# Order of weight loads into the four-slot staging pool around the start of `drive`, where the seven-product projections overlap the memory key/value projections

A Trainium2 kernel in Tile, reviewed for correctness before it was run.

## The reference

~~~python
import jax, jax.numpy as jnp
from jax import lax
import numpy as np
D_MODEL = 1024
BATCH = 1
SEQ = 1024
DEPTH = 1
CHUNK = 64
MEM_LEN = 256
CONV_DIM = D_MODEL
CONV_WIDTH = 3
SB_HEADS = 16
SB_HEAD_DIM = 64
SB_DIM = SB_HEADS * SB_HEAD_DIM
SB_BLOCK = 128
X_HEADS = 4
X_HEAD_DIM = 256
X_DIM = X_HEADS * X_HEAD_DIM
N_BRANCH = 3
D_FF = 4 * D_MODEL
EPS = 1e-6
IN_SPLITS = [CONV_DIM, CONV_DIM, CONV_DIM, SB_DIM, SB_DIM, SB_DIM, X_DIM, N_BRANCH * D_MODEL]
IN_COLS = int(sum(IN_SPLITS))
kernel_name = "hybrid_conv_stickbreaking_memxattn_block"
def rms_norm(x, g):
    xf = x.astype(jnp.float32)
    y = xf * lax.rsqrt(jnp.mean(xf * xf, axis=-1, keepdims=True) + EPS)
    return (y * g.astype(jnp.float32)).astype(x.dtype)
def causal_depthwise_conv(u, w):
    c = u.shape[-1]
    return lax.conv_general_dilated(
        u, w.astype(u.dtype)[:, None, :], window_strides=(1,),
        padding=[(CONV_WIDTH - 1, 0)],
        dimension_numbers=("NWC", "WIO", "NWC"),
        feature_group_count=c)
def stick_breaking_attention(q, k, v):
    seq = q.shape[2]
    scale = q.shape[-1] ** -0.5
    outs = []
    for start in range(0, seq, SB_BLOCK):
        end = start + SB_BLOCK
        qb = q[:, :, start:end]
        kb = k[:, :, :end]
        vb = v[:, :, :end]
        z = jnp.einsum("bhqd,bhkd->bhqk", qb, kb).astype(jnp.float32) * scale
        t_idx = start + jnp.arange(SB_BLOCK)[:, None]
        s_idx = jnp.arange(end)[None, :]
        past = s_idx < t_idx
        log_beta = jax.nn.log_sigmoid(z)
        log_1mb = jnp.where(past, jax.nn.log_sigmoid(-z), 0.0)
        between = lax.cumsum(log_1mb, axis=3, reverse=True) - log_1mb
        a = jnp.where(past, jnp.exp(log_beta + between), 0.0)
        outs.append(jnp.einsum("bhqk,bhkd->bhqd", a.astype(vb.dtype), vb))
    return jnp.concatenate(outs, axis=2)
def memory_cross_attention(xq, mem_n, w_mem_kv, q_norm_g, k_norm_g):
    b, s, _ = xq.shape
    m = mem_n.shape[1]
    q = xq.reshape(b, s, X_HEADS, X_HEAD_DIM)
    kv = mem_n @ w_mem_kv
    k, v = jnp.split(kv, 2, axis=-1)
    k = k.reshape(b, m, X_HEADS, X_HEAD_DIM)
    v = v.reshape(b, m, X_HEADS, X_HEAD_DIM)
    q = rms_norm(q, q_norm_g)
    k = rms_norm(k, k_norm_g)
    scores = jnp.einsum("bqhd,bkhd->bhqk", q, k).astype(jnp.float32) * (X_HEAD_DIM ** -0.5)
    p = jax.nn.softmax(scores, axis=-1).astype(v.dtype)
    o = jnp.einsum("bhqk,bkhd->bqhd", p, v)
    return o.reshape(b, s, X_DIM)
def setup_inputs(seed: int = 0) -> dict:
    key = jax.random.key(seed)
    ks = jax.random.split(key, 20)
    f32 = jnp.float32
    def nrm(k, shape, fan_in):
        return jax.random.normal(k, shape, f32) * (fan_in ** -0.5)
    def gain(k, shape):
        return 1.0 + 0.02 * jax.random.normal(k, shape, f32)
    L = DEPTH
    return {
        "x": jax.random.normal(ks[0], (BATCH, SEQ, D_MODEL), f32),
        "mem": jax.random.normal(ks[1], (BATCH, MEM_LEN, D_MODEL), f32),
        "g_mix": gain(ks[2], (L, D_MODEL)),
        "g_mem": gain(ks[3], (L, D_MODEL)),
        "w_in": nrm(ks[4], (L, D_MODEL, IN_COLS), D_MODEL),
        "conv_w": nrm(ks[5], (L, CONV_WIDTH, CONV_DIM), CONV_WIDTH),
        "w_conv_out": nrm(ks[6], (L, CONV_DIM, D_MODEL), CONV_DIM),
        "w_sb_out": nrm(ks[7], (L, SB_DIM, D_MODEL), SB_DIM),
        "q_norm_g": gain(ks[8], (L, X_HEAD_DIM)),
        "k_norm_g": gain(ks[9], (L, X_HEAD_DIM)),
        "w_mem_kv": nrm(ks[10], (L, D_MODEL, 2 * X_DIM), D_MODEL),
        "w_x_out": nrm(ks[11], (L, X_DIM, D_MODEL), X_DIM),
        "w_out": nrm(ks[12], (L, D_MODEL, D_MODEL), D_MODEL),
        "g_mlp": gain(ks[13], (L, D_MODEL)),
        "w_up": nrm(ks[14], (L, D_MODEL, D_FF), D_MODEL),
        "w_down": nrm(ks[15], (L, D_FF, D_MODEL), D_FF),
    }
def reference(x, mem, g_mix, g_mem, w_in, conv_w, w_conv_out, w_sb_out, q_norm_g,
              k_norm_g, w_mem_kv, w_x_out, w_out, g_mlp, w_up, w_down):
    b, s, d = x.shape
    split_idx = list(np.cumsum(IN_SPLITS)[:-1])
    for l in range(DEPTH):
        h = rms_norm(x, g_mix[l])
        proj = h @ w_in[l]
        c_h, c_b, c_c, sq, sk, sv, xq, gate_pre = jnp.split(proj, split_idx, axis=-1)
        y_conv = (c_b * causal_depthwise_conv(c_c * c_h, conv_w[l])) @ w_conv_out[l]
        to_heads = lambda t: t.reshape(b, s, SB_HEADS, SB_HEAD_DIM).transpose(0, 2, 1, 3)
        o_sb = stick_breaking_attention(to_heads(sq), to_heads(sk), to_heads(sv))
        y_sb = o_sb.transpose(0, 2, 1, 3).reshape(b, s, SB_DIM) @ w_sb_out[l]
        mem_n = rms_norm(mem, g_mem[l])
        y_x = memory_cross_attention(xq, mem_n, w_mem_kv[l], q_norm_g[l], k_norm_g[l]) @ w_x_out[l]
        gates = jax.nn.sigmoid(gate_pre.astype(jnp.float32)).astype(x.dtype)
        gates = gates.reshape(b, s, N_BRANCH, d)
        merged = gates[:, :, 0] * y_conv + gates[:, :, 1] * y_sb + gates[:, :, 2] * y_x
        x = x + merged @ w_out[l]
        h2 = rms_norm(x, g_mlp[l])
        x = x + jnp.square(jax.nn.relu(h2 @ w_up[l])) @ w_down[l]
    return x
_drawn_inputs = setup_inputs
def setup_inputs(seed=0):
    import zlib
    import numpy as np
    out = dict(_drawn_inputs(seed))
    spreads = {}
    factors = {'g_mix': 2.896, 'g_mem': 8.0, 'q_norm_g': 8.0, 'k_norm_g': 8.0, 'g_mlp': 12.154}
    for name, (base, spread) in spreads.items():
        noise = np.random.default_rng([zlib.crc32(name.encode()), seed]).standard_normal(out[name].shape)
        drawn = base * np.exp(spread * noise) if base else spread * noise
        out[name] = __import__('jax').numpy.asarray(drawn.astype(out[name].dtype))
    for name, factor in factors.items():
        out[name] = (out[name] * factor).astype(out[name].dtype)
    return out
~~~

## The kernel before

This version deadlocked:

~~~text
DeadlockException: Deadlock detected!
Tile t_163_843 (needed by I-844, InstMatmult from kernel.py::214) is waiting for a slot of tag 't' of pool 'ps_t' (bufs=2); all of that tag's slots are held by t_146_738, t_147_744.
Tile raw_134_691 (needed by I-692, InstDMACopy from kernel.py::61) is waiting for a slot of tag 'raw' of pool 'rawp' (bufs=4); all of that tag's slots are held by raw_115_592, raw_116_594, raw_132_687, raw_133_689.
If the tiles on a line above must be live at the same time, raise bufs= for their tag or give some of them another tag.
  line 1070, in kernel: with tile.TileContext(nc) as tc:
~~~

Parts that the change does not touch are left out, as marked.

~~~python
from contextlib import ExitStack
import numpy as np
import concourse.bass as bass
import concourse.tile as tile
from concourse import mybir
from concourse.masks import make_identity
from concourse._compat import with_exitstack
F32 = mybir.dt.float32
F32R = mybir.dt.float32r
AF = mybir.ActivationFunctionType
ALU = mybir.AluOpType
AX = mybir.AxisListType
P = 128
T = 1024
D = 1024
M = 256
KT = D // P
NPAIR = 8
NXH = 4
NM = M // P
FF = 4096
NQ = 4
EPS = 1e-6
C_CONV, C_GMIX, C_GMEM, C_GMLP, C_GQ, C_GK, C_N = 0, 24, 32, 40, 48, 50, 52
CT_H, CT_B, CT_C, CT_Q, CT_K, CT_XQ, CT_G = 0, 8, 16, 24, 32, 48, 56
N_PAGES = 40
# ... lines 27 to 29 left out
def block_kernel(ctx, tc, x, mem, small, w_in, w_v, w_kv, w_co, w_so, w_xo, w_out, w_up, w_dn, out):
    nc = tc.nc
    const = ctx.enter_context(tc.tile_pool(name="const", bufs=1))
    rawp = ctx.enter_context(tc.tile_pool(name="rawp", bufs=4))
    whlp = ctx.enter_context(tc.tile_pool(name="whlp", bufs=3))
    pgp = ctx.enter_context(tc.tile_pool(name="pgp", bufs=N_PAGES))
    stp = ctx.enter_context(tc.tile_pool(name="stp", bufs=8))
    hpp = ctx.enter_context(tc.tile_pool(name="hpp", bufs=3))
    ps_d = ctx.enter_context(tc.tile_pool(name="ps_d", bufs=3, space=bass.MemoryType.PSUM))
    ps_z = ctx.enter_context(tc.tile_pool(name="ps_z", bufs=2, space=bass.MemoryType.PSUM))
    ps_t = ctx.enter_context(tc.tile_pool(name="ps_t", bufs=2, space=bass.MemoryType.PSUM))
    ps_o = ctx.enter_context(tc.tile_pool(name="ps_o", bufs=1, space=bass.MemoryType.PSUM))
    dram = ctx.enter_context(tc.tile_pool(name="dram", bufs=1, space=bass.MemoryType.DRAM))
# ... lines 43 to 46 left out
    def page(dt=F32R, shape=(P, 1024)):
        return pgp.tile(list(shape), dt, tag="pg", name=nm("pg"))
    def stat(n):
        return stp.tile([P, n], F32, tag=f"st{n}", name=nm("st"))
    def pd():
        return ps_d.tile([P, 512], F32, tag="d", name=nm("d"))
    def pz():
        return ps_z.tile([P, 512], F32, tag="z", name=nm("z"))
    def pt():
        return ps_t.tile([P, 512], F32, tag="t", name=nm("t"))
    def po():
        return ps_o.tile([P, 512], F32, tag="o", name=nm("o"))
    def load(src):
        raw = rawp.tile([P, 1024], F32, tag="raw", name=nm("raw"))
# ... lines 61 to 69 left out
    def halves(raw, paged=False):
        if paged:
            hl = (page(), page())
        else:
            w = whlp.tile([P, 2, 1024], F32R, tag="whl", name=nm("whl"))
# ... lines 75 to 77 left out
    def unit(src, paged=False):
        return halves(load(src), paged)
    def split(src, hi, lo, scale=None):
        if scale is None:
# ... lines 82 to 96 left out
    ident = const.tile([P, P], F32, name="ident")
    make_identity(nc, ident)
    sm = const.tile([P, C_N], F32, name="sm")
    nc.sync.dma_start(out=sm, in_=small)
    mhalf = const.tile([P, 8], F32, name="mhalf")
    nc.vector.memset(mhalf, -0.5)
    ones = const.tile([P, 1], F32, name="ones")
    nc.vector.memset(ones, 1.0)
    zero = const.tile([P, 1], F32, name="zero")
# ... lines 106 to 126 left out
            tiles.append(t)
        return tiles
    def norm_transpose(rows, dst, gcol):
        n = len(rows) * P
        for k in range(KT):
            tp = pt()
            for i, r in enumerate(rows):
                nc.tensor.transpose(tp[:, i * P : (i + 1) * P], r[:, k * P : (k + 1) * P], ident)
            hi, lo = dst(k)
            split(tp[:, 0:n], hi, lo, scale=sm[:, gcol + k : gcol + k + 1])
            yield
    def run(gen):
        for _ in gen:
            pass
    def chain(*gens):
        for g in gens:
            yield from g
    def fill(gen, n):
        for _ in range(n):
            next(gen, None)
    def weave(a, b, n=1):
        for _ in a:
            fill(b, n)
        run(b)
    def mm3_steps(ps, pairs, cuts=2):
        n = len(pairs)
        for i, ((ah, al), (bh, bl)) in enumerate(pairs):
            nc.tensor.matmul(ps, lhsT=ah, rhs=bh, start=i == 0, stop=False)
            nc.tensor.matmul(ps, lhsT=ah, rhs=bl, start=False, stop=False)
            nc.tensor.matmul(ps, lhsT=al, rhs=bh, start=False, stop=i == n - 1)
            if (i + 1) % (n // cuts) == 0:
                yield
    def project_steps(w, th, done, cuts=2):
        ps = pd()
        yield from mm3_steps(
            ps, [(cut(w, k * P, (k + 1) * P), hx(k, th)) for k in range(KT)], cuts
        )
        done(ps)
    def project(w, th):
        got = []
        for _ in project_steps(w, th, got.append):
            pass
        return got[0]
    order = tc.keep_in_program_order
    def vec(out, a, op, b):
        order(nc.vector.tensor_tensor(out=out, in0=a, in1=b, op=op))
    def act(out, in_, f=AF.Copy, **kw):
        order(nc.scalar.activation(out, in_, f, **kw))
    def flat(t):
        return t.rearrange("p a b -> p (a b)")
    def pair(dt=F32):
        return page(dt, (P, 2, 512))
    owed = []
    def settle():
        while owed:
            lo, src, hi = owed.pop(0)
            vec(lo, src, ALU.subtract, f32v(hi))
    def split_o(src, hi, lo):
        act(hi, src)
        settle()
        owed.append((lo, src, hi))
    def split_pair(t):
        hi, lo = pair(F32R), pair(F32R)
        split_o(flat(t), flat(hi), flat(lo))
        return [(hi[:, j, :], lo[:, j, :]) for j in range(2)]
    def whl_pair(src):
        w = whlp.tile([P, 2, 1024], F32R, tag="whl", name=nm("whl"))
        split_o(src, w[:, 0, :], w[:, 1, :])
        return [cut((w[:, 0, :], w[:, 1, :]), j * 512, j * 512 + 512) for j in range(2)]
    def chain_mm(ps, a, b, first=False, last=False):
        n = len(a)
        settle()
        for i, ((ah, al), (bh, bl)) in enumerate(zip(a, b)):
            go = dict(skip_group_check=not first)
            m_ = nc.tensor.matmul(ps, lhsT=ah, rhs=bh, start=first and i == 0, stop=False, **go)
            if i == 0:
                order(m_)
            nc.tensor.matmul(ps, lhsT=ah, rhs=bl, start=False, stop=False, **go)
            nc.tensor.matmul(ps, lhsT=al, rhs=bh, start=False, stop=i == n - 1, **go)
    class Seconds:
        def __init__(self, gcol, keep=None):
            self.gcol, self.keep = gcol, keep
            self.h = {n: [None] * 4 for n in ("11", "21", "12", "22", "t1", "t2", "t3", "t4")}
            self.raw, self.new, self.p22 = [None] * 4, [None] * 4, None
        def tile(self, rows, k, dst):
            tp = pt()
            for i, r in enumerate(rows):
                nc.tensor.transpose(tp[:, i * P : (i + 1) * P], r[:, k * P : (k + 1) * P], ident)
            nc.scalar.activation(dst, tp, AF.Copy, scale=sm[:, self.gcol + k : self.gcol + k + 1])
        def first(self, rows):
            for kk in range(4):
                raw = self.raw[kk] = pair()
                for j in range(2):
                    self.tile(rows, kk + 4 * j, raw[:, j, :])
                    yield
                hi, lo = pair(F32R), pair(F32R)
                split(flat(raw), flat(hi), flat(lo))
                self.h["11"][kk], self.h["21"][kk] = ((hi[:, j, :], lo[:, j, :]) for j in range(2))
        def second_a(self, rows, kk):
            r0, r1, ta = self.raw[kk], pair(), pair()
            for j in range(2):
                self.tile(rows, kk + 4 * j, r1[:, j, :])
            if self.keep:
                nc.gpsimd.dma_start(out=self.keep[kk // 2][:, kk % 2, :], in_=r1[:, 0, :])
            vec(ta[:, 0, :], r1[:, 0, :], ALU.subtract, r0[:, 0, :])
            vec(ta[:, 1, :], r1[:, 1, :], ALU.subtract, ta[:, 0, :])
            self.h["t1"][kk], self.h["t2"][kk] = split_pair(ta)
            vec(r0[:, 0, :], r1[:, 1, :], ALU.subtract, r1[:, 0, :])
            vec(r0[:, 1, :], r0[:, 1, :], ALU.subtract, ta[:, 1, :])
            self.new[kk] = r1
        def second_b(self, kk):
            self.h["t3"][kk], self.h["t4"][kk] = split_pair(self.raw[kk])
            if kk % 2 == 0:
                self.p22 = pair(F32R), pair(F32R)
            j = kk % 2
            self.h["22"][kk] = tuple(t_[:, j, :] for t_ in self.p22)
            split_o(self.new[kk][:, 1, :], *self.h["22"][kk])
    def col4(w):
        return [cut(w, kk * P, kk * P + P) for kk in range(4)]
    class Unit:
        def __init__(self, s1, s2, sec):
            self.s1_, self.s2_, self.h = s1, s2, sec.h
        def load(self):
            self.r1 = load(self.s1_)
            self.r2 = load(self.s2_)
        def w1(self):
            self.a11, self.a12 = whl_pair(self.r1)
        def w2(self):
            self.sa = pair()
            a21, a22 = self.r2[:, 0:512], self.r2[:, 512:1024]
            vec(self.sa[:, 1, :], a21, ALU.add, a22)
            vec(self.sa[:, 0, :], self.sa[:, 1, :], ALU.subtract, self.r1[:, 0:512])
            self.s2, self.s1 = whl_pair(flat(self.sa))
        def w3(self):
            sb = pair()
            vec(sb[:, 0, :], self.r1[:, 0:512], ALU.subtract, self.r2[:, 0:512])
            vec(sb[:, 1, :], self.r1[:, 512:1024], ALU.subtract, self.sa[:, 0, :])
            self.s3, self.s4 = whl_pair(flat(sb))
        def w4(self):
            w = pair(F32R)
            self.a22 = (w[:, 0, :], w[:, 1, :])
            split_o(self.r2[:, 512:1024], *self.a22)
        def half(self):
            return hpp.tile([P, 512], F32, tag="hp", name=nm("xh"))
        def p1(self):
            self.a, self.x0 = pd(), self.half()
            chain_mm(self.a, col4(self.a11), self.h["11"], first=True)
            act(self.x0, self.a)
        def p2(self):
            c = pz()
            chain_mm(c, col4(self.a12), self.h["21"], first=True, last=True)
            vec(self.dst(0, 0), c, ALU.add, self.x0)
            self.post(0, 0)
        def p6(self):
            chain_mm(self.a, col4(self.s2), self.h["t2"])
            self.xu = pair()
            act(self.xu[:, 0, :], self.a)
        def p5(self):
            self.c = pz()
            chain_mm(self.c, col4(self.s1), self.h["t1"], first=True)
            act(self.xu[:, 1, :], self.c)
        def p7(self):
            chain_mm(self.a, col4(self.s3), self.h["t3"])
            vec(self.dst(1, 1), self.a, ALU.add, self.xu[:, 1, :])
            self.post(1, 1)
        def p3(self):
            chain_mm(self.c, col4(self.s4), self.h["22"], last=True)
            vec(self.dst(0, 1), self.c, ALU.add, self.xu[:, 0, :])
            self.post(0, 1)
        def p4(self):
            chain_mm(self.a, col4(self.a22), self.h["t4"], last=True)
            self.direct(self.a)
        tiles = None
        def dst(self, i, j):
            if self.tiles is None:
                self.tiles = [None, None]
            if self.tiles[i] is None:
                self.tiles[i] = pair()
            return self.tiles[i][:, j, :]
        def post(self, i, j):
            pass
        def direct(self, a):
            act(self.dst(1, 0), a)
        def fin(self):
            pass
    def drive(U, hooks, late=None):
        NU = len(U)
        pairs = [(1, u) for u in range(4)] + [(2, 0), (2, 1), (3, 0), (3, 1)]
        for u in range(2, NU):
            pairs += [(k, u) for k in ((1, 2, 3) if u >= 4 else (2, 3))]
        def prep(n):
            if n < len(pairs):
                k, u = pairs[n]
                getattr(U[u], f"w{k}")()
        def hook(n, i):
            hooks.get((n, i), lambda: None)()
        for u in range(4):
            U[u].r1 = load(U[u].s1_)
        for n in range(2):
            prep(n)
        done = None
        for n, (k, u) in enumerate(pairs):
            un = U[u]
            first, second = ((un.p1, un.p2), (un.p6, un.p5), (un.p7, un.p3))[k - 1]
            final = n == len(pairs) - 1
            if final and late:
                late(0)
            first()
            prep(n + 2)
            if n in (0, 1):
                U[n].r2 = load(U[n].s2_)
            if n + 1 < len(pairs) and pairs[n + 1][0] == 3:
                v = pairs[n + 1][1]
                U[v].w4()
                if v + 2 < NU:
                    U[v + 2].load()
            hook(n, 0)
            if final and late:
                late(1)
            second()
            if done:
                done.fin()
                done = None
            hook(n, 1)
            if k == 3:
                if final and late:
                    late(2)
                un.p4()
                done = un
        done.fin()
    q_scr = [[dram.tile([P, 1024], F32, name=f"qscr_{h}_{d2}") for d2 in range(2)] for h in range(NXH)]
    u_scr = [dram.tile([P, 1024], F32, name=f"uscr_{c}") for c in range(KT)]
    kv_scr = [[dram.tile([P, 1024], F32, name=f"kvscr_{n}_{i}") for i in range(NM)] for n in range(2)]
    h12_scr = [dram.tile([P, 2, 512], F32, name=f"h12scr_{i}") for i in range(2)]
    sec_h = Seconds(C_GMIX, h12_scr)
    def hx(k, th):
        return sec_h.h[("11", "12", "21", "22")[2 * (k // 4) + th]][k % 4]
    kv_w = {}
    def kv_load(cg):
        kv_w[cg] = [load(w_kv[cg, kp]) for kp in range(2)]
    def kv_split(cg):
        kv_w[cg] = [halves(r, kp == 1) for kp, r in enumerate(kv_w[cg])]
    def kv(cg):
        us = kv_w.pop(cg)
        to = kn if cg < 4 else vr
        for i in range(NM):
            ps = pd()[:, 0:256]
            yield from mm3_steps(
                ps,
                [
                    (cut(mem_t[k], i * P, (i + 1) * P), cut(us[k // 4], (k % 4) * 256, (k % 4) * 256 + 256))
                    for k in range(KT)
                ],
                4,
            )
            c0 = (cg % 4) * 256
            nc.scalar.copy(to[i][:, c0 : c0 + 256], ps)
    def k_norm(i):
        ss = stat(4)
        junk = page(F32)
        for h in range(NXH):
            nc.scalar.activation(
                junk[:, h * 256 : h * 256 + 256],
                kn[i][:, h * 256 : h * 256 + 256],
                AF.Square,
                accum_out=ss[:, h : h + 1],
            )
        r = rstd(ss, 4, 256)
        for h in range(NXH):
            nc.vector.tensor_scalar_mul(
                kn[i][:, h * 256 : h * 256 + 256], kn[i][:, h * 256 : h * 256 + 256], r[:, h : h + 1]
            )
        nc.gpsimd.dma_start(out=kv_scr[0][i], in_=kn[i])
    mrows = load_rows(mem, 0, NM)
    kv_load(0)
    kv_load(1)
    xrows = load_rows(x, 0, 4)
    mts = [normed(t) for t in mrows]
    mnt = [(page(), page()) for _ in range(2)]
    mem_t = [cut(mnt[k // 4], (k % 4) * M, (k % 4 + 1) * M) for k in range(KT)]
    kv_split(0)
    run(norm_transpose(mts, lambda k: mem_t[k], C_GMEM))
    kv_split(1)
    kv_load(2)
    kn = [page(F32) for _ in range(NM)]
    run(kv(0))
    rows0 = [normed(t) for t in xrows]
    kv_load(3)
    run(kv(1))
    xrows = load_rows(x, 512, 4)
    kv_split(2)
    weave(sec_h.first(rows0), kv(2))
    kv_split(3)
    kv_load(4)
    rows1 = [normed(t) for t in xrows]
    run(kv(3))
    kv_load(5)
    for i in range(NM):
        k_norm(i)
    del kn
    vr = [page(F32) for _ in range(NM)]
    kv_split(4)
    run(kv(4))
    def kv_late(cg):
        kv_split(cg)
        if cg + 1 < 8:
            kv_load(cg + 1)
        run(kv(cg))
        if cg == 7:
            for i in range(NM):
                nc.gpsimd.dma_start(out=kv_scr[1][i], in_=vr[i])
            pin[0] = False
    class QUnit(Unit):
        def __init__(self, h):
            super().__init__(w_in[CT_XQ + 2 * h], w_in[CT_XQ + 2 * h + 1], sec_h)
            self.to = q_scr[h]
        def fin(self):
            for i in range(2):
                nc.gpsimd.dma_start(out=self.to[i], in_=flat(self.tiles[i]))
    def tap(c, j):
        return sm[:, C_CONV + 3 * c + j : C_CONV + 3 * c + j + 1]
    def taps(c, prod, cv, act, stt):
        act(cv, prod, AF.Copy, scale=tap(c, 2))
        for j in (1, 2):
            stt(
                out=cv[:, j:1024],
                in0=prod[:, 0 : 1024 - j],
                scalar=tap(c, 2 - j),
                in1=cv[:, j:1024],
                op0=ALU.mult,
                op1=ALU.add,
            )
    class HUnit(Unit):
        def __init__(self, c):
            super().__init__(w_in[CT_H + c], w_in[CT_H + c + 1], sec_h)
    class CUnit(Unit):
        def __init__(self, c, hu):
            super().__init__(w_in[CT_C + c], w_in[CT_C + c + 1], sec_h)
            self.c0, self.hu = c, hu
        def fin(self):
            self.cv = []
            for i in range(2):
                prod = flat(self.tiles[i])
                vec(prod, prod, ALU.mult, flat(self.hu.tiles[i]))
                cv = flat(self.hu.tiles[i])
                taps(self.c0 + i, prod, cv, act, lambda **kw: order(nc.vector.scalar_tensor_tensor(**kw)))
                self.cv.append(cv)
            self.tiles = self.hu.tiles = None
    class BUnit(Unit):
        def __init__(self, c, cu):
            super().__init__(w_in[CT_B + c], w_in[CT_B + c + 1], sec_h)
            self.c0, self.cu = c, cu
        def fin(self):
            for i in range(2):
                b = flat(self.tiles[i])
                vec(b, b, ALU.mult, self.cu.cv[i])
                nc.gpsimd.dma_start(out=u_scr[self.c0 + i], in_=b)
            self.cu.cv = self.tiles = None
    units = [QUnit(h) for h in range(NXH)]
    for c in range(2, KT, 2):
        hu = HUnit(c)
        cu = CUnit(c, hu)
        units += [hu, cu, BUnit(c, cu)]
    def a_(kk, cg=None):
        def go():
            sec_h.second_a(rows1, kk)
            if cg:
                kv_late(cg)
        return go
    def b_(sec, kk):
        return lambda: sec.second_b(kk)
    hooks = {(0, 1): a_(0, 5), (1, 0): a_(1), (1, 1): a_(2, 6), (2, 0): a_(3, 7)}
    hooks.update({(4 + kk // 2, kk % 2): b_(sec_h, kk) for kk in range(4)})
    drive(units, hooks)
    h12 = [load(t.rearrange("p a b -> p (a b)")) for t in h12_scr]
    kn = [page(F32) for _ in range(NM)]
    for i in range(NM):
        nc.sync.dma_start(out=kn[i], in_=kv_scr[0][i])
    for kk in range(4):
        if kk % 2 == 0:
            p12 = pair(F32R), pair(F32R)
        j = kk % 2
        sec_h.h["12"][kk] = tuple(t_[:, j, :] for t_ in p12)
        split_o(h12[kk // 2][:, j * 512 : j * 512 + 512], *sec_h.h["12"][kk])
    o_scr = [
        [dram.tile([P, 1024], F32, name=f"oscr_{b}_{k}") for k in range(KT)] for b in range(2)
    ]
    g_scr = [
        [dram.tile([P, 1024], F32, name=f"gscr_{b}_{k}") for k in range(KT)] for b in range(3)
    ]
    v_scr = [dram.tile([P, 4, 1024], F32, name=f"vscr_{c}") for c in range(2)]
    kx_t = [(page(), page()) for _ in range(2)]
    def kx(h, d2):
        dt_ = 2 * h + d2
        return cut(kx_t[dt_ // 4], (dt_ % 4) * M, (dt_ % 4 + 1) * M)
    def k_transpose():
        for dp in range(4):
            tp = pt()
            for d2 in range(2):
                for i in range(NM):
                    nc.tensor.transpose(
                        tp[:, d2 * M + i * P : d2 * M + (i + 1) * P],
                        kn[i][:, (2 * dp + d2) * P : (2 * dp + d2 + 1) * P],
                        ident,
                    )
            yield
            for d2 in range(2):
                hi, lo = kx(dp, d2)
                split(tp[:, d2 * M : d2 * M + M], hi, lo, scale=sm[:, C_GK + d2 : C_GK + d2 + 1])
            yield
    def xq_load(h):
        return {"raw": [load(q_scr[h][d2]) for d2 in range(2)]}
    def xq_split(st):
        st["q"] = [(page(), page()) for _ in range(2)]
        sq = [page(F32) for _ in range(2)]
        for d2 in range(2):
            raw = st["raw"][d2]
            nc.scalar.activation(sq[d2], raw, AF.Square)
            split(raw, *st["q"][d2], scale=sm[:, C_GQ + d2 : C_GQ + d2 + 1])
        nc.gpsimd.tensor_tensor(out=sq[0], in0=sq[0], in1=sq[1], op=ALU.add)
        st["sq"] = sq[0]
    def xq_scale(st):
        sq = st["sq"]
        pss = pt()
        for t in range(8):
            nc.tensor.matmul(
                pss[:, t : t + 1], lhsT=sq[:, t * P : (t + 1) * P], rhs=ones, start=True, stop=True
            )
        r = rstd(pss[:, 0:8], 8, 256)
        st["sc"], st["nsc"] = stat(8), stat(8)
        nc.vector.tensor_scalar_mul(st["sc"], r, 1.0 / 16.0)
        nc.vector.tensor_scalar_mul(st["nsc"], r, -1.0 / 16.0)
    def x_scores(h, st, th):
        q, sc, nsc = st["q"], st["sc"], st["nsc"]
        p = page(F32, (P, 4, M))
        for tp2 in range(2):
            ps = pz()
            for t2 in range(2):
                t = 4 * th + 2 * tp2 + t2
                mm3(
                    ps[:, t2 * M : t2 * M + M],
                    [(cut(q[d2], t * P, (t + 1) * P), kx(h, d2)) for d2 in range(2)],
                )
            t0 = 4 * th + 2 * tp2
            mx = stat(2)
            nc.vector.reduce_max(mx, ps.rearrange("p (a m) -> p a m", a=2), axis=AX.X)
            nb = stat(2)
            nc.vector.tensor_tensor(out=nb, in0=mx, in1=nsc[:, t0 : t0 + 2], op=ALU.mult)
            su = stat(2)
            for t2 in range(2):
                nc.scalar.activation(
                    p[:, 2 * tp2 + t2, :],
                    ps[:, t2 * M : t2 * M + M],
                    AF.Exp,
                    scale=sc[:, t0 + t2 : t0 + t2 + 1],
                    bias=nb[:, t2 : t2 + 1],
                    accum_out=su[:, t2 : t2 + 1],
                )
            rs = stat(2)
            nc.vector.reciprocal(rs, su)
            for t2 in range(2):
                nc.vector.tensor_scalar_mul(p[:, 2 * tp2 + t2, :], p[:, 2 * tp2 + t2, :], rs[:, t2 : t2 + 1])
        return p
    def x_transpose(p):
        pT = (page(), page())
        for i in range(NM):
            tp = pt()
            for t4 in range(4):
                nc.tensor.transpose(tp[:, t4 * P : (t4 + 1) * P], p[:, t4, i * P : (i + 1) * P], ident)
            split(tp, pT[0][:, i * 512 : i * 512 + 512], pT[1][:, i * 512 : i * 512 + 512])
        return pT
    def x_values(h, th, pT):
        for d2 in range(2):
            ps = pd()
            c0 = h * 256 + d2 * P
            mm3(ps, [(cut(vx[i], c0, c0 + P), cut(pT, i * 512, i * 512 + 512)) for i in range(NM)])
            ob = hpp.tile([P, 512], F32, tag="hp", name=nm("ox"))
            nc.scalar.copy(ob, ps)
            nc.gpsimd.dma_start(out=o_scr[1][2 * h + d2][:, th * 512 : th * 512 + 512], in_=ob)
    def v_steps():
        us = [unit(w_v[0, kp], True) for kp in range(4)]
        for cg in range(2):
            un = []
            for j in range(8):
                if cg == 0 and j >= 4:
                    un.append(unit(w_v[1, j - 4], True))
                ps = pd()
                yield from mm3_steps(
                    ps,
                    [
                        (
                            cut(hx(k, j // 4), (j % 4) * P, (j % 4) * P + P),
                            cut(us[k // 2], (k % 2) * 512, (k % 2) * 512 + 512),
                        )
                        for k in range(KT)
                    ],
                )
                vv = hpp.tile([P, 512], F32, tag="hp", name=nm("vv"))
                nc.scalar.copy(vv, ps)
                nc.gpsimd.dma_start(
                    out=v_scr[cg][:, :, j * P : (j + 1) * P], in_=vv.rearrange("p (a e) -> p a e", a=4)
                )
            us = un
    A, B = slice(0, 64), slice(64, 128)
    def sb_qk(p, st):
        ka, kb, la, lb = page(), page(), page(), page()
        w = unit(w_in[CT_K + p])
        for th in range(2):
            s = slice(th * 512, th * 512 + 512)
            def done(ps):
                nc.scalar.copy(ka[A, s], ps[A])
                nc.scalar.copy(kb[B, s], ps[B])
                nc.vector.tensor_tensor(out=la[A, s], in0=ps[A], in1=f32v(ka[A, s]), op=ALU.subtract)
                nc.vector.tensor_tensor(out=lb[B, s], in0=ps[B], in1=f32v(kb[B, s]), op=ALU.subtract)
            yield from project_steps(w, th, done)
        for t_, to, from_ in ((ka, B, A), (kb, A, B), (la, B, A), (lb, A, B)):
            nc.sync.dma_start(out=f32v(t_[to]), in_=f32v(t_[from_]))
        qa, qb = page(), page()
        w = unit(w_in[CT_Q + p])
        for th in range(2):
            s = slice(th * 512, th * 512 + 512)
            def done(ps):
                nc.scalar.copy(qa[A, s], ps[A])
                nc.scalar.copy(qb[B, s], ps[B])
                nc.vector.tensor_tensor(out=qa[B, s], in0=ps[A], in1=f32v(qa[A, s]), op=ALU.subtract)
                nc.vector.tensor_tensor(out=qb[A, s], in0=ps[B], in1=f32v(qb[B, s]), op=ALU.subtract)
            yield from project_steps(w, th, done)
        st.update(q=(qa, qb), k=(ka, kb), kl=(la, lb))
    def sb_v(p):
        raw = load(v_scr[p // 4][:, p % 4, :])
        v = []
        for jh in range(2):
            vt = page(F32R, (P, 4, 2, P))
            to = vt.rearrange("p j h e -> p (j h) e")
            src = raw[:, jh * 512 : jh * 512 + 512].rearrange("p (a e) -> p a e", a=8)
            split(src, to[:, :, 0:64], to[:, :, 64:128])
            v.append(vt)
        return v
    ROWS = ((A, B), (B, A))
    def sb_weights(st, hd, i):
        q, kh, kl = st["q"][hd], st["k"][hd], st["kl"][hd]
        W = (i + 1) * P
        be, eo = page(F32), page(F32)
        ts_ = slice(i * P, (i + 1) * P)
        for c in range(1 + (i >= 4)):
            w = W if i < 4 else W // 2
            cs = slice(w * c, w * c + w)
            z = pz()
            nc.tensor.matmul(z[:, 0:w], lhsT=q[:, ts_], rhs=kh[:, cs], start=True, stop=False)
            nc.tensor.matmul(z[:, 0:w], lhsT=q[:, ts_], rhs=kl[:, cs], start=False, stop=True)
            nc.scalar.activation(eo[:, cs], z[:, 0:w], AF.Sigmoid, scale=-0.125)
            nc.scalar.activation(be[:, cs], z[:, 0:w], AF.Sigmoid, scale=0.125)
        for t_, fill_ in ((eo, 1.0), (be, 0.0)):
            nc.gpsimd.affine_select(
                out=t_[:, W - P : W],
                in_=t_[:, W - P : W],
                pattern=[[-1, P]],
                compare_op=ALU.is_gt,
                fill=fill_,
                base=0,
                channel_multiplier=1,
            )
        rev = eo[:, W - 1 :: -1]
        nc.vector.tensor_tensor_scan(
            out=rev, data0=rev, data1=zero.broadcast_to([P, W]), initial=1.0, op0=ALU.mult, op1=ALU.add
        )
        nc.vector.tensor_tensor(out=be[:, 0 : W - 1], in0=be[:, 0 : W - 1], in1=eo[:, 1:W], op=ALU.mult)
        return be
    def sb_transpose(be, i, aT):
        tcol = slice((i % 2) * P, (i % 2) * P + P)
        for c in range(1 + (i >= 4)):
            n = min(4, i + 1 - 4 * c)
# ... lines 699 to 708 left out
    def sb_values(st, hd, g, aT):
# ... lines 710 to 722 left out
        tmp = hpp.tile([P, 512], F32, tag="hp", name=nm("tmp"))
# ... lines 724 to 728 left out
    def gate_steps(b, d):
        w = unit(w_in[CT_G + 8 * b + d])
        g = page(F32)
        for th in range(2):
            yield from project_steps(
                w,
                th,
                lambda ps: nc.scalar.activation(g[:, th * 512 : th * 512 + 512], ps, AF.Sigmoid),
            )
        nc.gpsimd.dma_start(out=g_scr[b][d], in_=g)
    u0 = []
    def conv_steps(c):
# ... lines 741 to 743 left out
        for th in range(2):
            s = slice(th * 512, th * 512 + 512)
            yield from project_steps(w, th, lambda ps: nc.scalar.copy(ch[:, s], ps))
        w = unit(w_in[CT_C + c])
        for th in range(2):
            s = slice(th * 512, th * 512 + 512)
            yield from project_steps(
                w, th, lambda ps: nc.vector.tensor_tensor(out=prod[:, s], in0=ps, in1=ch[:, s], op=ALU.mult)
            )
        cv = ch
# ... lines 754 to 769 left out
    st0 = xq_load(0)
    vr = [load(kv_scr[1][i]) for i in range(NM)]
    weave(k_transpose(), vgen)
    vx = [halves(r, True) for r in vr]
# ... lines 774 to 804 left out
    for p in range(NPAIR):
# ... lines 806 to 818 left out
        for hd in range(2):
            aT = {}
            for i in range(8):
# ... lines 822 to 831 left out
                if i % 2:
                    todo.append((step[0] + 3, lambda st=st, hd=hd, g=i // 2, aT=aT: sb_values(st, hd, g, aT.pop(g))))
                seen += weight[i]
                goal = nfill * seen // total
                half = (goal - used + 1) // 2
                fill(more, half)
                todo.sort(key=lambda e: e[0])
                flush(0)
                fill(more, goal - used - half)
# ... lines 841 to 857 left out
    for b, wsrc in ((0, w_co), (1, w_so), (2, w_xo)):
        ob, ob_next = ob_next, []
        for d in range(KT):
# ... lines 861 to 864 left out
            if b == 2 and d >= 6:
                wo.append(unit(w_out[0, d - 6], True))
            g = load(g_scr[b][d])
            w = unit(wsrc[d])
            for th in range(2):
# ... lines 870 to 884 left out
    x_scr = [dram.tile([P, 1024], F32, name=f"xscr_{t}") for t in range(8)]
    f_scr = {
        (n, q): dram.tile([P, 4, 512], F32, name=f"fscr_{n}_{q}")
# ... lines 888 to 947 left out
    late = rows[4:8]
    hooks = {
        at: lambda kk=kk: sec_f.second_a(late, kk) for kk, at in enumerate(((0, 1), (1, 0), (1, 1), (2, 0)))
    }
    hooks.update({(4 + kk // 2, kk % 2): b_(sec_f, kk) for kk in range(4)})
    NAMES = ("11", "s1", "s2", "s4", "s3", "12", "22")
    TO = ((0, 0), (4, 1), (0, 1), (0, 1), (4, 1), (0, 0), (4, 0))
    PARTS = 7 * NQ
# ... lines 956 to 963 left out
    def fetch(n):
# ... lines 965 to 967 left out
        raws[n] = [
            load(f_scr[NAMES[j], q][:, 2 * kp : 2 * kp + 2, :].rearrange("p a b -> p (a b)")) for kp in range(2)
        ]
        if j == 1:
# ... lines 972 to 994 left out
    def ahead(i):
# ... lines 996 to 998 left out
        else:
            prep(0, i - 1)
    drive([FUnit(u) for u in range(16)], hooks, ahead)
    for t in range(8):
        acc[t] = page(F32)
# ... lines 1004 to 1057 left out
def kernel(**inputs):
# ... lines 1059 to 1062 left out
    for name, v in _layout(inputs).items():
        v = np.ascontiguousarray(v)
        arrays[f"in_{name}"] = v
        args.append(
            nc.dram_tensor(f"in_{name}", v.shape, mybir.dt.from_np(v.dtype), kind="ExternalInput").ap()
        )
    args.append(nc.dram_tensor("out_0", (T, D), F32, kind="ExternalOutput").ap())
# ... lines 1070 to 1074 left out
~~~

## The change

The change reorders staging-buffer loads so that the first four units' `r1` weights no longer compete with the sixth key/value weight pair. `kv_load(5)` moves from before `k_norm` to a new hook, `(-1, 0)`, which runs after the first two weight splits have been issued. Units 0 and 1 now give up their first `r1` after `w1` and fetch `r1` and `r2` together later through `load()`, as units 2 and 3 already did. The four `raw` slots then rotate through the opening units without a cycle.

~~~diff
--- before.py
+++ after.py
@@ -323,8 +323,9 @@
         for u in range(4):
             U[u].r1 = load(U[u].s1_)
         for n in range(2):
             prep(n)
+        hook(-1, 0)
         done = None
         for n, (k, u) in enumerate(pairs):
             un = U[u]
             first, second = ((un.p1, un.p2), (un.p6, un.p5), (un.p7, un.p3))[k - 1]
@@ -332,16 +333,18 @@
             if final and late:
                 late(0)
             first()
             prep(n + 2)
-            if n in (0, 1):
-                U[n].r2 = load(U[n].s2_)
+            if n == 1:
+                U[0].load()
             if n + 1 < len(pairs) and pairs[n + 1][0] == 3:
                 v = pairs[n + 1][1]
                 U[v].w4()
                 if v + 2 < NU:
                     U[v + 2].load()
             hook(n, 0)
+            if n == 2:
+                U[1].load()
             if final and late:
                 late(1)
             second()
             if done:
@@ -419,9 +422,8 @@
     kv_split(3)
     kv_load(4)
     rows1 = [normed(t) for t in xrows]
     run(kv(3))
-    kv_load(5)
     for i in range(NM):
         k_norm(i)
     del kn
     vr = [page(F32) for _ in range(NM)]
@@ -494,9 +496,9 @@
                 kv_late(cg)
         return go
     def b_(sec, kk):
         return lambda: sec.second_b(kk)
-    hooks = {(0, 1): a_(0, 5), (1, 0): a_(1), (1, 1): a_(2, 6), (2, 0): a_(3, 7)}
+    hooks = {(-1, 0): lambda: kv_load(5), (0, 1): a_(0, 5), (1, 0): a_(1), (1, 1): a_(2, 6), (2, 0): a_(3, 7)}
     hooks.update({(4 + kk // 2, kk % 2): b_(sec_h, kk) for kk in range(4)})
     drive(units, hooks)
     h12 = [load(t.rearrange("p a b -> p (a b)")) for t in h12_scr]
     kn = [page(F32) for _ in range(NM)]
~~~

## The check

The check is the build for the chip, then a run in the instruction-level simulator with its race detector on. The run must end, and the outputs must be finite and agree with the reference within bounds. The ways it can end:

A. it passes
B. a data race: two accesses to the same memory (SBUF, PSUM or DRAM) that nothing orders, a PSUM bank conflict among them
C. a semaphore race: a wait that different increments can meet, or an increment or clear that is not ordered with a wait and can change what the wait sees
D. deadlock or hang: instructions wait on each other for ever, whether the build finds the cycle, the simulator stops, or the run times out
E. NaN or inf turns up in an output or on the way
F. wrong values: finite, but they differ from the reference by more than the check allows
G. a read of memory that was never written or still holds another tile's data, or an access out of bounds
H. the build refuses the kernel: no space, an operand or instruction that the hardware rules do not allow, or a check of the builder such as low-precision accumulation
I. the chip stops the program with an error

## The review, before the run

**Old cycle, tag `raw` (4 slots).** Counting names, `raw_115`/`raw_116` are `kv_load(5)` and `raw_132` to `raw_134` are `U[0..2].r1`. `U[2].r1` needed a slot. The kv 5 pair is freed by `kv_split(5)`, whose `whl` tile is first written after `U[2].w1`'s, and that write needs `U[2].r1`. `U[0].r1` and `U[1].r1` stayed live until `w3`.

**New `raw` order.** U0–U3 `r1` fill the four slots.
- kv5a takes U0's slot after its lo subtraction, issued by the settle in `U[1].w1`. kv5b takes U1's slot after the settle in `U[0].p1`.
- kv 6 takes U2's slot (settled in `U[0].p2`) and a slot freed by `kv_split(5)`.
- `U[0].load()` at n=1 takes the other kv 5 slot and U3's, which is freed after `prep(3)` and the settle in `second_a` at hook `(1, 0)`.
- kv 7 follows kv 6, and `U[1].load()` at n=2 follows `kv_split(7)`.
- `U[0].w2` is issued at n=2 and `U[1].w2` at n=3, both after their reloads.

The old cycle is gone and no `raw` cycle replaces it.

**Trace-time safety.** `kv_w[5]` is filled at `hook(-1, 0)`, before `kv_late(5)` pops it. The second `drive` has no `(-1, 0)` key and falls to the empty lambda. Reloading `r1` from `s1_` gives the same data.

**Tag `whl` (3 slots).** At hook `(2, 0)` the live tiles are `U[2].w1`, `U[3].w1` and `U[0].w2`. `kv_split(7)` needs a fourth, and the earliest release is `U[2].p2`, which comes after the hook. This survives only if kv 7's splits may slip behind that chain. The body of `split` and the use of `pin` are not shown, so this is doubtful.

**Tag `d` (PSUM, `bufs=3`).** This place deserves the least trust. `p1` does `self.a, self.x0 = pd(), self.half()`. The same `self.a` is accumulated in `p6` and `p7` and last read after `p4` by `self.direct(self.a)`. One bank is therefore held from `p1` through `p4`.

`pairs = [(1, u) for u in range(4)] + [(2, 0), (2, 1), (3, 0), (3, 1)]` runs `p1` for U0 to U3 at n=0..3. `U[0].p4` comes only at n=6.

| Step | Live in `d` |
|---|---|
| n=0 `p1`, then kv(5) | U0.a, plus two transient tiles |
| n=1 `p1`, then kv(6) | U0.a, U1.a, plus one slot used twice |
| n=2 `p1` | U0.a, U1.a, U2.a: full |
| hook (2,0), kv(7) `pd()` | a fourth is needed |
| n=3 `p1` | U3.a is also needed |

No slot returns before `U[0].p4`, so the question is whether that chain can run ahead.
- `chain_mm` passes its first matmul to `order`, so `U[0].p6` stays behind `U[3].p1`, which waits for `U3.a`.
- Without that ordering, the page tag still blocks. `U[3].p2` first writes its `dst(0, 0)` page from `x0`, which is copied from `U3.a`.
- `U[0].p6`'s `self.xu = pair()` page comes later in code order, so it must wait. `p7` cannot overwrite `a` until `xu` has been copied out, so `p4` never runs.

kv(7) and `U3.a` wait for U0.a, and U0.a waits for U3. The earlier report never reached this point because it stopped around n=1. The change touches neither the order of `pairs` nor `bufs=3`.

**Other PSUM.** `z` has two slots, and U0.c and U1.c fit from `p5` to `p3`. `t` drains once `second_a`'s pages can be written. The accumulation flags have one `start` per `a` or `c` tile, each in its own bank. The Trainium skill's PSUM page says a later `first_mm` in the same bank would clear the written bits, and none occurs here.

**Numerics.** The arithmetic is untouched: `a` gathers P1+P6+P7+P4, and `c` gathers P5+P3.

Chances: A 2%, B 0.5%, C 0.5%, D 94%, E 0.3%, F 0.7%, G 0.5%, H 1.3%, I 0.2%.

Forecast: D

## The result

The version deadlocked.

~~~text
DeadlockException: Deadlock detected!
Tile raw_197_1070 (needed by I-1071, InstDMACopy from kernel.py::61) is waiting for a slot of tag 'raw' of pool 'rawp' (bufs=4); all of that tag's slots are held by raw_159_837, raw_160_839, raw_178_909, raw_179_911.
Tile whl_192_1009 (needed by I-1010, InstTensorCopy from kernel.py::65) is waiting for a slot of tag 'whl' of pool 'whlp' (bufs=3); all of that tag's slots are held by whl_140_716, whl_158_835, whl_185_984.
If the tiles on a line above must be live at the same time, raise bufs= for their tag or give some of them another tag.
  line 1072, in kernel: with tile.TileContext(nc) as tc:
~~~

## The repair

A later version passed the same check. Against the failing version:

~~~diff
--- before.py
+++ after.py
@@ -260,22 +260,23 @@
         def w3(self):
             sb = pair()
             vec(sb[:, 0, :], self.r1[:, 0:512], ALU.subtract, self.r2[:, 0:512])
             vec(sb[:, 1, :], self.r1[:, 512:1024], ALU.subtract, self.sa[:, 0, :])
             self.s3, self.s4 = whl_pair(flat(sb))
         def w4(self):
             w = pair(F32R)
             self.a22 = (w[:, 0, :], w[:, 1, :])
             split_o(self.r2[:, 512:1024], *self.a22)
+        bank = staticmethod(pd)
         def half(self):
             return hpp.tile([P, 512], F32, tag="hp", name=nm("xh"))
         def p1(self):
-            self.a, self.x0 = pd(), self.half()
+            self.a, self.x0 = self.bank(), self.half()
             chain_mm(self.a, col4(self.a11), self.h["11"], first=True)
             act(self.x0, self.a)
         def p2(self):
             c = pz()
             chain_mm(c, col4(self.a12), self.h["21"], first=True, last=True)
             vec(self.dst(0, 0), c, ALU.add, self.x0)
             self.post(0, 0)
         def p6(self):
             chain_mm(self.a, col4(self.s2), self.h["t2"])
@@ -319,18 +320,19 @@
                 k, u = pairs[n]
                 getattr(U[u], f"w{k}")()
         def hook(n, i):
             hooks.get((n, i), lambda: None)()
         for u in range(4):
             U[u].r1 = load(U[u].s1_)
         for n in range(2):
             prep(n)
         hook(-1, 0)
+        U[3].bank = po
         done = None
         for n, (k, u) in enumerate(pairs):
             un = U[u]
             first, second = ((un.p1, un.p2), (un.p6, un.p5), (un.p7, un.p3))[k - 1]
             final = n == len(pairs) - 1
             if final and late:
                 late(0)
             first()
             prep(n + 2)
@@ -367,19 +369,19 @@
     kv_w = {}
     def kv_load(cg):
         kv_w[cg] = [load(w_kv[cg, kp]) for kp in range(2)]
     def kv_split(cg):
         kv_w[cg] = [halves(r, kp == 1) for kp, r in enumerate(kv_w[cg])]
     def kv(cg):
         us = kv_w.pop(cg)
         to = kn if cg < 4 else vr
         for i in range(NM):
-            ps = pd()[:, 0:256]
+            ps = pz()[:, 0:256]
             yield from mm3_steps(
                 ps,
                 [
                     (cut(mem_t[k], i * P, (i + 1) * P), cut(us[k // 4], (k % 4) * 256, (k % 4) * 256 + 256))
                     for k in range(KT)
                 ],
                 4,
             )
             c0 = (cg % 4) * 256
@@ -491,31 +493,32 @@
         units += [hu, cu, BUnit(c, cu)]
     def a_(kk, cg=None):
         def go():
             sec_h.second_a(rows1, kk)
             if cg:
                 kv_late(cg)
         return go
     def b_(sec, kk):
         return lambda: sec.second_b(kk)
-    hooks = {(-1, 0): lambda: kv_load(5), (0, 1): a_(0, 5), (1, 0): a_(1), (1, 1): a_(2, 6), (2, 0): a_(3, 7)}
+    hooks = {(-1, 0): lambda: kv_load(5), (0, 1): a_(0, 5), (1, 0): a_(1), (1, 1): a_(2, 6), (2, 0): a_(3), (2, 1): lambda: kv_late(7)}
     hooks.update({(4 + kk // 2, kk % 2): b_(sec_h, kk) for kk in range(4)})
     drive(units, hooks)
     h12 = [load(t.rearrange("p a b -> p (a b)")) for t in h12_scr]
     kn = [page(F32) for _ in range(NM)]
     for i in range(NM):
         nc.sync.dma_start(out=kn[i], in_=kv_scr[0][i])
     for kk in range(4):
         if kk % 2 == 0:
             p12 = pair(F32R), pair(F32R)
         j = kk % 2
         sec_h.h["12"][kk] = tuple(t_[:, j, :] for t_ in p12)
         split_o(h12[kk // 2][:, j * 512 : j * 512 + 512], *sec_h.h["12"][kk])
+    settle()
     o_scr = [
         [dram.tile([P, 1024], F32, name=f"oscr_{b}_{k}") for k in range(KT)] for b in range(2)
     ]
     g_scr = [
         [dram.tile([P, 1024], F32, name=f"gscr_{b}_{k}") for k in range(KT)] for b in range(3)
     ]
     v_scr = [dram.tile([P, 4, 1024], F32, name=f"vscr_{c}") for c in range(2)]
     kx_t = [(page(), page()) for _ in range(2)]
     def kx(h, d2):
~~~

## Which parts matter

Each of these was run through the same check:

- only the part of the repair at lines 500 to 500 (from `hooks = {(-1, 0): lambda: kv_load(5), (0, 1): a_(0, 5), (1, 0): a_(1),`) of the failing version: deadlocked ("DeadlockException: Deadlock detected! / Tile d_199_1036 (needed by I-1037, InstMatmult from kernel.py::154) is waiting for a slot of tag 'd' of pool 'ps_d' (bufs=3); all of that tag's slots are held by d_138_700, d_156_819, d_182_965. / Tile raw_221_1196 (needed by I-1197, InstDMACopy from kernel.py::61) is waiting for a slot of tag 'raw' of pool 'rawp' (bufs=4); all of that tag's slots are held by raw_159_837, raw_160_839, raw_192_1009, raw_193_1011.")
- the repair without its part at lines 376 to 376 (from `ps = pd()[:, 0:256]`) of the failing version: deadlocked ("DeadlockException: Deadlock detected! / Tile d_199_1036 (needed by I-1037, InstMatmult from kernel.py::154) is waiting for a slot of tag 'd' of pool 'ps_d' (bufs=3); all of that tag's slots are held by d_138_700, d_156_819, d_182_965. / Tile raw_221_1196 (needed by I-1197, InstDMACopy from kernel.py::61) is waiting for a slot of tag 'raw' of pool 'rawp' (bufs=4); all of that tag's slots are held by raw_159_837, raw_160_839, raw_192_1009, raw_193_1011.")
- the repair without its part at lines 513 to 513 (from `o_scr = [`) of the failing version: read memory that it had not written, or went out of bounds ("RuntimeError: Attempt to read data for sbuf tensor pg_393_2620 (id: 324) accessed memory that's potentially conflicting with /   - pg_147_751 (line 48, id: 127)")
- only the part of the repair at lines 269 to 269 (from `def half(self):`) of the failing version: deadlocked, as before
- only the part of the repair at lines 328 to 328 (from `done = None`) of the failing version: deadlocked, as before
- only the part of the repair at lines 376 to 376 (from `ps = pd()[:, 0:256]`) of the failing version: deadlocked, as before

## Why

**Which tiles these are.** `nm` numbers tiles in code order. In the older report `raw_132` is `U[0].r1`. With the two names of `kv_load(5)` moved later, it becomes number 130. Counting on from there meets every number the tool printed.

| Tile | Written at | Last reader |
|---|---|---|
| `whl_140` | `U[2].w1`, n=0 | `U[2].p2`, n=2 |
| `whl_158` | `U[3].w1`, n=1 | `U[3].p2`, n=3 |
| `whl_185` | `U[0].w2`, n=2 | `U[0].p5`, n=4 |
| `whl_192` (waiter) | `kv_split(7)`, hook (2, 0) | |
| `raw_159`, `raw_160` | `U[0].load()`, n=1 | `U[0].w3` at n=4, `w4` at n=5 |
| `raw_178`, `raw_179` | `kv_load(7)`, hook (1, 1) | `kv_split(7)`, hook (2, 0) |
| `raw_197` (waiter) | `U[1].load()`, n=2 | |

**The first cycle.** `kv_split(7)` sits in `(2, 0): a_(3, 7)`, before `second()` of n=2. All three `whl` slots then hold unit weights. The earliest release is `U[2].p2`, later in code than the waiter. `U[1].load()` comes after the hook and needs a kv 7 slot, which only that split frees. The `raw` line follows from the `whl` line.

`chain_mm` passes the first matmul of `U[2].p2` to `order`, so it stays behind the matmuls of `kv(7)`, which read what the split writes. `raw_179` goes to pages, and no page wait is reported, yet it too is still held. That suggests the splits are kept in program order in the lines left out, with the later ordered work behind them.

**A second cycle behind it.** With only line 500 repaired, the `whl` line disappears. The report becomes `d_199_1036`, the first bank of `kv(7)`. It is held by `d_138_700`, `d_156_819` and `d_182_965`, which are `U[0..2].a`. Each is held from `p1` until `direct` reads it at the end of `p4`, and `U[0].p4` comes only at n=6. The `raw_221` line is `U[2].load()` at n=5, waiting on slots of U0 and U1.

**What the repair does.**
- Line 500 moves `kv_late(7)` to `(2, 1)`. `U[2].p2` is now ahead of the split and `whl_140` can be released.
- Line 376 takes the kv bank from `pz()`, whose tiles drain quickly until the first `p5` at n=4, after the last kv product. The repair without it deadlocks on `d_199` again, and alone it deadlocks as before. So line 376 is needed beside line 500. The repair without line 500 was not run, but no other edit touches the `whl` tag.
- `bank = staticmethod(pd)`, `self.bank()` and `U[3].bank = po` give the fourth long-lived accumulator the `ps_o` bank. By count it is required: `U[3].p1` at n=3 needs a fourth `d` bank, and no holder returns one before n=6. Line 269 alone and line 328 alone each deadlock as before. The repair without the bank change was not run.
- The added `settle()` has no part in the deadlock. Without it, the otherwise repaired version fails on a conflicting read of `pg_393_2620`. `split_o` leaves its last `lo` in `owed`, and `v_steps` reads `hx(...)` through `mm3_steps`, which does not settle. Counting names on through `drive` gives number 393 to the `lo` page of the second `p12`, whose second half is that pending write.

These edits are a cure: each removes a wait or a missing write, and no check is weakened. The runs do not settle the hidden ordering of the splits, and they do not test the repair without the bank change, which rests on the count.

## On a chip

The deadlock is found while the kernel is built, so no program reaches a chip. If the same waits were emitted the engines would wait for ever; the Trainium skill's "Debugging Trainium Hangs" lists an unsatisfiable set of dependencies as a cause of hangs, and beyond that nothing shown tests it.

## The review in hindsight

The forecast was right, and the deciding step was counting how long `self.a` lives against `bufs=3`. The run with line 500 alone confirmed it: `kv(7)` waits for U0.a, U1.a and U2.a.

The tool stopped earlier, though, at the `whl` cycle. The review listed its three holders correctly: "the live tiles are `U[2].w1`, `U[3].w1` and `U[0].w2`". It then left that as "doubtful" and gave least trust to `d`.

"The old cycle is gone and no `raw` cycle replaces it" holds for that tag taken alone, since the reported `raw` wait hangs on the `whl` one. Its own list said that `U[1].load()` "follows `kv_split(7)`". Joined to the `whl` paragraph, that line gives the reported `raw` wait.

"The arithmetic is untouched" is true of the change, but the review did not follow `owed` to its end. The last `split_o` before `kx_t` leaves a `lo` pending, and `mm3_steps`, which `v_steps` uses on it, has no `settle()`. The run without the repair's `settle()` failed on that page, behind the deadlock.

## What to carry to other kernels

When a load or split is moved to break a slot cycle, recount every tag at every hook, PSUM banks included, and place each holder's last reader in code order against the waiter. Deadlocks stack: here one repaired line exposed a second cycle in another pool, and a third fault waited behind both. Where writes are deferred in a list such as `owed`, check that the list is drained before the next reader that does not drain it itself.
